# A change to a kernel

A Trainium2 kernel in raw Bass. Each change is traced through the code before it is run; then its result is given, and at the end why.

## The inputs

From the reference program:

~~~python
D_MODEL = 2048
BATCH = 1
SEQ = 256
DEPTH = 1
DEC_BATCH = 8
DEC_SEQ = 1
PAST_LEN = 2048
PAGE_SIZE = 128
A_HEADS = 4
A_DK = 128
A_DV = 128
A_WIDTH = A_HEADS * A_DV
B_HEADS = 8
B_DK = 128
B_DV = 128
B_WIDTH = B_HEADS * B_DV
C_BLOCKS = 8
C_WIDTH = 512
C_BLOCK = C_WIDTH // C_BLOCKS
RG_C = 8.0
CONV_W = 4
MIX_WIDTH = A_WIDTH + B_WIDTH + C_WIDTH
D_FF = -(-8 * D_MODEL // (3 * 256)) * 256
CHUNK = 64
NORM_EPS = 1e-6
L2_EPS = 1e-6
IN_SIZES = (A_HEADS * A_DK, A_HEADS * A_DK, A_WIDTH, A_WIDTH,
            B_HEADS * B_DK, B_HEADS * B_DK, B_WIDTH, B_WIDTH,
            B_HEADS, B_HEADS,
            C_WIDTH, C_WIDTH)
IN_TOTAL = sum(IN_SIZES)
kernel_name = "hybrid_hgrn2_gdn_rglru_decode_step"
~~~

The reference program's inputs, by name, type and shape:

~~~text
x_prompt: float32 [1, 256, 2048]
x_sample: float32 [8, 1, 2048]
state_hgrn: float32 [1, 8, 4, 128, 128]
state_gdn: float32 [1, 8, 8, 128, 128]
state_gdn_conv: float32 [1, 8, 3, 3072]
state_rglru_h: float32 [1, 8, 512]
state_rglru_conv: float32 [1, 8, 3, 512]
ln_mix_pre: float32 [1, 2048]
ln_mix_post: float32 [1, 2048]
ln_ffn_pre: float32 [1, 2048]
ln_ffn_post: float32 [1, 2048]
w_in: float32 [1, 2048, 7184]
w_out: float32 [1, 2048, 2048]
a_lb_logits: float32 [1, 512]
a_norm: float32 [1, 128]
b_conv_w: float32 [1, 4, 3072]
b_A_log: float32 [1, 8]
b_dt_bias: float32 [1, 8]
b_norm: float32 [1, 128]
c_conv_w: float32 [1, 4, 512]
c_conv_b: float32 [1, 512]
c_wa: float32 [1, 8, 64, 64]
c_ba: float32 [1, 512]
c_wx: float32 [1, 8, 64, 64]
c_bx: float32 [1, 512]
c_lam: float32 [1, 512]
w_gate: float32 [1, 2048, 5632]
w_up: float32 [1, 2048, 5632]
w_down: float32 [1, 5632, 2048]
~~~

## The kernel

This version passes the check below. Parts that the changes do not touch are left out, as marked.

~~~python
from contextlib import ExitStack
from math import log
import concourse.bass as bass
from concourse import mybir
F32 = mybir.dt.float32
F32R = mybir.dt.float32r
ALU = mybir.AluOpType
ACT = mybir.ActivationFunctionType
AX = mybir.AxisListType
ds = bass.ds
P = 128
L = 256
NB = 8
T = L + NB
# ... lines 15 to 26 left out
LEVELS = 7
CONVW = 4
XW = 3 + L + NB * CONVW
# ... lines 30 to 48 left out
def hybrid_layer(nc, x_prompt, x_sample, state_hgrn, state_gdn, state_gdn_conv, state_rglru_h, state_rglru_conv,
# ... lines 50 to 54 left out
    with ExitStack() as ctx:
        at = [16640]
        place = {}
        def put(name, shape, dt=F32, offset=None):
            size = 4
            for s in shape[1:]:
                size *= s
            if offset is None:
                offset = at[0]
                at[0] += -(-size // 32) * 32
            assert offset + size <= 229368, (name, offset + size)
            place[name] = offset
            return nc.alloc_sbuf_tensor_at(name, [*shape], dt, offset=offset)
# ... lines 68 to 75 left out
        masks = put("masks", [P, 1 + LEVELS, P])
# ... lines 77 to 81 left out
        ident = masks[:, 0, :]
        eps = consts[:, 0:1]
        overlay = at[0]
# ... lines 85 to 92 left out
        hist_b = put("hist_b", [P, NB, 3, 24])
        gates = put("gates", [P, 6, 4, 4])
        sgates = put("sgates", [P, 2, 4, 16])
        lamc = put("lamc", [P, 2, 4])
# ... lines 97 to 102 stand in the diff
        nrm = put("nrm", [P, 2, 2, T])
        oT = put("oT", [P, 2, T])
        nwT = put("nwT", [P, 2, P])
        decay = put("decay", [P, 4, P])
        eb = put("eb", [P, 4, P])
        kb = put("kb", [P, 4, P])
# ... lines 109 to 112 left out
        QK = put("QK", [P, 4, P])
        TT = put("TT", [P, 4, P])
        u = put("u", [P, 4, P])
        Ss = put("Ss", [P, 16, P])
# ... lines 117 to 120 left out
        TM = rsv[:, 512:1024].rearrange("p (x t) -> p x t", x=4)
        lev = put("lev", [P, LEVELS, 512], offset=place["decay"])
        prod = sqv[:, 0:1024].rearrange("p (l t) -> p l t", l=8)
        attT = TT
        qA = u[:, :, :].rearrange("p (j c) t -> p j (c t)", j=2)
        q_s = small[:, 2, :]
        v_s = small[:, 4, :]
        bA = sqv[:, 0:512].rearrange("p (x t) -> p x t", x=4)
# ... lines 129 to 134 stand in the diff
        wbd = put("wbd", [P, 2, 4, P])
        xtok = [put("xtok0", [P, D], offset=place["kb"]), put("xtok1", [P, D], offset=place["sq"]),
                put("xtok2", [P, D], offset=place["AT"])]
        xn = put("xn", [P, 3, D], offset=place["cat_hi"])
        hF = put("hF", [P, KT, T], offset=place["cat_hi"])
        stage = put("stage", [P, 8, P], offset=place["nrm"])
        bab = put("bab", [16, T], offset=place["decay"])
        gw = put("gw", [P, KT, 16], offset=place["cat_hi"] + 12 * D)
        gw_hi = put("gw_hi", [P, KT, 16], F32R, offset=place["cat_hi"] + 12 * D + 1024)
        gw_lo = put("gw_lo", [P, KT, 16], F32R, offset=place["cat_hi"] + 12 * D + 2048)
        xss = put("xss", [P, 2, 3], offset=place["decay"] + 3840)
        gt = put("gt", [P, 3, 16], offset=place["decay"] + 2048)
        zz = put("zz", [P, 6, 28], offset=place["decay"] + 2304)
        sel = put("sel", [8, 2, 8, 8], offset=place["decay"] + 3072)
        bcA = put("bcA", [P, 8], offset=place["decay"] + 3648)
        bcD = put("bcD", [P, 8], offset=place["decay"] + 3680)
        gb = put("gb", [P, 2, 16], offset=place["decay"] + 3712)
        mixg = put("mixg", [P, KT, T], offset=place["decay"])
        rows = put("rows", [P, 4, P], offset=place["sq"])
        hid_hi = put("hid_hi", [P, FT, T], F32R, offset=overlay)
        hid_lo = put("hid_lo", [P, FT, T], F32R, offset=overlay + FT * T * 4)
        after = overlay + 2 * FT * T * 4
        sqo = put("sqo", [P, 2, 2, T], offset=after)
        sacc = put("sacc", [P, 2, T], offset=after + 32 * T)
        sgate = put("sgate", [P, 2, T], offset=after + 16 * T)
        hidF = put("hidF", [P, 2, T], offset=after + 24 * T)
        ffg = put("ffg", [P, KT, T], offset=place["act_lo"])
        ytok = put("ytok", [P, 3, D], offset=overlay)
        ps = ctx.enter_context(nc.psum_tensor("ps", [P, 8, 512], F32))
        def acc(par):
            return ps[:, 2 * par:2 * par + 2, 0:T]
        def quad(bank):
            return ps[:, bank, :].rearrange("p (x t) -> p x t", x=4)
# ... lines 168 to 192 left out
        mx = {n: sem("mx_" + n) for n in (
# ... lines 194 to 202 left out
            "kb",
# ... lines 204 to 209 left out
            "at",
# ... lines 211 to 224 left out
            "oc",
            "ks",
            "qkp",
# ... lines 228 to 233 stand in the diff
            "osq",
            "oss",
            "oln",
# ... lines 237 to 243 left out
        a_ = {n: sem("ha_" + n) for n in (
# ... lines 245 to 257 left out
            "at",
# ... lines 259 to 282 left out
        def _(sp):
# ... lines 284 to 288 left out
            def load(c, slot, src, first=False):
                if not first:
                    sp.wait_ge(lo_done, c - RING + 1)
                sp.dma_start(raw[:, slot], src).then_inc(raw_in[slot], 16)
# ... lines 293 to 317 left out
            sp.dma_start(bcA[:, :], b_A_log.broadcast_to([P, 8])).then_inc(bc_in, 16)
            sp.dma_start(bcD[:, :], b_dt_bias.broadcast_to([P, 8])).then_inc(bc_in, 16)
# ... lines 320 to 347 left out
            for q in range(4):
                cols = slice(512 * q, 512 * q + 512)
                for t, n in enumerate((P, P, NB)):
                    dst = y_prompt[0, t * P:(t + 1) * P, cols] if t < 2 else y_sample[:, 0, cols]
# ... lines 352 to 355 left out
                    sp.dma_start(dst, ytok[0:n, t, cols]).then_inc(y_out, 16)
            sp.wait_ge(y_out, 16 * 12)
        @block.gpsimd
        def _(pool):
# ... lines 360 to 388 left out
            def history(n, slot, tile0, is_c=False):
                if not isinstance(n, int) or n > 0:
                    pool.wait_ge(conv_done, n)
                hv = params[:, C_HIST:C_HIST + 96].rearrange("p (b j k) -> p b j k", j=3, k=4) if is_c else hist_b
                wv = params[:, C_CONV:C_CONV + 16].rearrange("p (j k) -> p j k", k=4) if is_c else \
                    params[:, B_CONV:B_CONV + 96].rearrange("p (j k) -> p j k", k=24)
                for t in range(2):
                    dst = xraw[:, slot, t, 3 + L:XW].rearrange("p (b j) -> p b j", j=CONVW)
                    src = hv[:, :, :, ds(tile0 + t, 1)].rearrange("p b j o -> p b (j o)")
                    pool.tensor_copy(dst[:, :, 0:3], src).then_inc(hist_in, 1)
# ... lines 399 to 402 left out
            def states(n, k, src):
                if not isinstance(n, int) or n > 0:
                    pool.wait_ge(mx["st"], 64 * n)
                settled()
                for j in range(2):
# ... lines 408 to 414 stand in the diff
                    pool.dma_start(dst_s[0, :, ds(2 * k + j, 1)].rearrange("b o d e -> d (b o) e"),
                                   Ss[:, 8 * j:8 * j + 8, :]).then_inc(mx["st"], 16)
                    pool.dma_start(dst_p[0, 0, ds(2 * k + j, 1)].rearrange("o d e -> d (o e)"),
                                   S[:, j, 1, :]).then_inc(mx["st"], 16)
            def b_mixer(n, between=None):
                states(n, n, state_gdn)
                pool.wait_ge(mx["dec"], n + 1)
                pool.tensor_tensor(decay[:, :, :], decay[:, :, :],
                                   upper[:, :].unsqueeze(1).broadcast_to([P, 4, P]), ALU.mult).then_inc(mx["cau"], 1)
                pool.wait_ge(mx["at"], 2 * n + 2)
                for l in range(2, LEVELS + 1):
# ... lines 426 to 431 left out
                    pool.tensor_tensor(AL, AT[:, :, :], masks[:, l, :].unsqueeze(1).broadcast_to([P, 4, P]),
# ... lines 433 to 440 left out
            for w, src in enumerate((c_wa, c_wx)):
                for h in range(2):
                    pool.dma_start(wbd[64 * h:64 * h + 64, w, :, 64 * h:64 * h + 64],
                                   src[0, h:8:2].rearrange("n i j -> i n j")).then_inc(wbd_in, 16)
# ... lines 445 to 465 left out
            for b in range(NB):
                src = rows[24 * b:24 * b + 24, 1] if b < 5 else rows[24 * (b - 5):24 * (b - 5) + 24, 2]
                pool.dma_start(o_gconv_s[0, b, 2].rearrange("(k p) -> k p", p=P), src).then_inc(tl_out, 16)
# ... lines 469 to 478 left out
        def _(pe):
# ... lines 480 to 499 left out
            pe.transpose(ps[:, 6, 0:112], stage[0:112, 0], ident[0:112, 0:112]).then_inc(par0_pe, 1)
# ... lines 501 to 522 left out
            def turn_x(q):
# ... lines 524 to 527 left out
                for k in range(4):
                    last = pe.transpose(ps[:, TURN_BANKS[q % 3], k * P:k * P + n],
                                        xtok[t][0:n, (k0 + k) * P:(k0 + k) * P + P], ident[0:n, 0:n])
# ... lines 531 to 545 left out
            def turn_gates():
                pe.wait_ge(st_dve, 7)
                for t in range(3):
                    n = P if t < 2 else NB
                    last = pe.transpose(ps[0:n, 6, 16 * t:16 * t + 16], bab[0:16, t * P:t * P + n], ident[0:16, 0:16])
                last.then_inc(st_pe, 1)
            def gating():
                pe.wait_ge(st_dve, 31)
                g2 = gt[:, 0:2, 8:16]
# ... lines 555 to 560 stand in the diff
                    if not isinstance(n, int) or n > 0:
                        pe.wait_ge(mx["ors"], n)
                    for i in range(4):
                        last = pe.matmul(ps[:, 4 + i, 0:T], ones[:, :], sq[:, i], start=True, stop=True)
                    last.then_inc(mx["ss"], 1)
                if hp == 3:
                    pe.wait_ge(mx["ln"], n + 1)
                    pe.wait_ge(mx["pair"], 2 * n + 2)
                    for x in range(4):
                        pe.matmul(ps[:, 4, x * P:x * P + P], pair[:, F_G, x:x + 1].broadcast_to([P, P]), upper[:, :],
                                  start=True, stop=True)
                    for x in range(4):
                        pe.matmul(ps[:, 5, x * P:x * P + P], pair[:, F_BETA, x:x + 1].broadcast_to([P, P]), ident,
                                  start=True, stop=True)
                    for x in range(4):
                        last = pe.transpose(ps[:, 7, x * P:x * P + P],
                                            qkv[:, 2, x // 2, (x % 2) * P:(x % 2) * P + P], ident)
                    last.then_inc(mx["bc"], 1)
                if hp == 5:
                    pe.wait_ge(mx["nrm"], 2 * n + 2)
                    for x in range(4):
                        last = pe.transpose(ps[:, 6, x * P:x * P + P],
                                            nrm[:, 1, x // 2, (x % 2) * P:(x % 2) * P + P], ident)
                    last.then_inc(mx["tr"], 1)
                if 7 <= hp <= 10:
# ... lines 586 to 588 left out
                    for x in range(4 * hp - 28, 4 * hp - 24):
                        last = pe.matmul(ps[:, 7, 2 * x:2 * x + 2], Ss[:, x, :],
                                         nrm[:, :, x // 8, L + x % 8], start=True, stop=True)
                    if hp == 10:
                        last.then_inc(mx["ks"], 1)
                if hp == 6:
                    pe.wait_ge(mx["kb"], n + 1)
                    pe.wait_ge(mx["eb"], n + 1)
                    pe.wait_ge(mx["d"], 2 * n + 2)
                    for x in range(4):
                        kn = nrm[:, 1, x // 2, (x % 2) * P:(x % 2) * P + P]
                        pe.matmul(ps[:, 4, x * P:x * P + P], kn, kb[:, x, :], start=True, stop=True)
# ... lines 601 to 606 stand in the diff
                if 12 <= hp <= 23:
                    l = 2 + (hp - 12) // 2
                    if hp % 2 == 0:
                        pe.wait_ge(mx["al"], 6 * n + l - 1)
                        pe.wait_ge(mx["t"], 12 * n + 2 * l - 3)
                        for x in range(4):
                            last = pe.matmul(ps[:, 4, x * P:x * P + P], AL[:, x, :], TM[:, x, :], start=True, stop=True)
                        last.then_inc(mx["x"], 1)
                    else:
                        pe.wait_ge(mx["xc"], 6 * n + l - 1)
                        for x in range(4):
                            last = pe.matmul(ps[:, 5, x * P:x * P + P], XM[:, x, :], TT[:, x, :], start=True, stop=True)
                        if l == LEVELS - 1:
                            for x in range(4):
# ... lines 621 to 636 stand in the diff
                        pe.matmul(ps[:, 4, j * P:j * P + P], TT[:, 2 * j, :], vb[:, 2 * j, :], start=True, stop=True)
                    for j in range(2):
                        last = pe.matmul(ps[:, 5, j * P:j * P + P], kbe[:, 2 * j + 1, :], TT[:, 2 * j + 1, :],
# ... lines 640 to 647 left out
                if hp == 26:
                    pe.wait_ge(mx["s1c"], n + 1)
                    for j in range(2):
                        o = ps[:, 4, 256 + j * P:256 + j * P + P]
                        pe.matmul(o, TT[:, 2 * j + 1, :], vb[:, 2 * j + 1, :], start=True, stop=False)
                        last = pe.matmul(o, nwT[:, j, :], S[:, j, 0, :], start=False, stop=True)
                    last.then_inc(mx["u1"], 1)
                if hp == 27:
# ... lines 656 to 659 left out
                    for x in range(4):
                        o = ps[:, 6, x * P:x * P + P]
                        last = pe.matmul(o, u[:, x, :], QK[:, x, :], start=True, stop=(x % 2 == 0))
# ... lines 663 to 673 left out
            def a_step(hp, n, k):
                if hp == 8:
                    pe.wait_ge(a_["wp"], 2 * k + 1)
                    pe.wait_ge(mx["ors"], n)
                    for x in range(4):
                        pe.transpose(ps[:, 6, x * P:x * P + P], kend_f[:, x, :], ident)
                    for x in range(4):
# ... lines 681 to 705 stand in the diff
                    pe.matmul(ps[:, b0, 0:P], nrm[:, 0, x // 2, t], qA[:, x // 2, t], start=True, stop=True)
                    for l in range(1, LEVELS + 1):
                        w = lev[:, l - 1, x * P:x * P + P]
                        last = pe.matmul(ps[:, b0 + l // 4, (l % 4) * P:(l % 4) * P + P], w, w, start=True, stop=True)
                    last.then_inc(a_["at"], 1)
                if 24 <= hp <= 26:
                    if hp == 24:
                        pe.wait_ge(a_["pr"], 8 * k + 8)
                    for x in range((0, 6, 11)[hp - 24], (6, 11, 16)[hp - 24]):
                        last = pe.matmul(ps[:, 7, x:x + 1], Ss[:, x, :], q_s[:, x:x + 1], start=True, stop=True)
# ... lines 716 to 803 left out
            pe.transpose(ps[0:80, 6, 3 * P:4 * P], tc[:, 0:80], ident).then_inc(tl_pe, 1)
# ... lines 805 to 870 left out
        def _(act):
            def A(out, in_, f=ACT.Copy, **kw):
                return act.activation(out, in_, f, **kw)
# ... lines 874 to 931 left out
            def evac_conv(g, par, n, slot, tail, tile0):
                acc_ready(g)
                act.wait_ge(hist_in, 4 * n + 4)
                A(xraw[:, slot, :, 3:3 + L], acc(par)[:, :, 0:L]).then_inc(raw_q, 1)
                new = xraw[:, slot, :, 3 + L:XW].rearrange("p t (b j) -> p t b j", j=CONVW)[:, :, :, 3]
                A(new, acc(par)[:, :, L:T]).then_inc(raw_q, 1)
                A(tail[:, 0:11, ds(tile0, 2)], acc(par)[:, :, L - 3:T].rearrange("p t k -> p k t"))\
                    .then_inc(drained[par], 1)
            def silu_conv(n, which, f=ACT.Silu):
                act.wait_ge(conv_done, n + 1)
                A(qkv[:, which, :, 0:L], conv[:, :, 0:L], f).then_inc(silu_done, 1)
                A(qkv[:, which, :, L:T], conv[:, :, L + 3:CW:CONVW], f).then_inc(silu_done, 1)
# ... lines 944 to 949 stand in the diff
                last.then_inc(mx["sdec"], 1)
            def b_step(pos, n):
                first = isinstance(n, int) and n == 0
# ... lines 953 to 965 left out
                if pos == 2:
                    act.wait_ge(mx["d"], 2 * n + 1)
                    A(eb[:, :, :], quad(4), ACT.Exp).then_inc(mx["eb"], 1)
                if pos == 3:
                    act.wait_ge(mx["d"], 2 * n + 2)
                    A(decay[:, :, :], decay[:, :, :], ACT.Exp).then_inc(mx["dec"], 1)
                if 6 <= pos <= 11:
# ... lines 973 to 978 stand in the diff
                        act.wait_ge(mx["pair"], 2 * n + 2)
                    decay_states(n, pos - 6, spair[:, 0, :])
                if pos == 12:
                    act.wait_ge(mx["u0"], n + 1)
                    A(u[:, 0:4:2, :], quad(4)[:, 0:2]).then_inc(mx["u0c"], 1)
                    A(nwT[:, :, :], quad(5)[:, 0:2], scale=-1.0).then_inc(mx["u0c"], 1)
                    act.wait_ge(mx["s1"], n + 1)
                    A(S[:, :, 0, :], quad(6)[:, 0:2]).then_inc(mx["s1c"], 1)
                if pos == 13:
                    act.wait_ge(mx["u1"], n + 1)
                    A(u[:, 1:4:2, :], quad(4)[:, 2:4]).then_inc(mx["u1c"], 1)
                finish(pos, n)
            def finish(pos, n):
                if pos == 13:
                    act.wait_ge(mx["so"], n + 1)
                    A(oT[:, :, 0:L], ps[:, 6, :].rearrange("p (j t) -> p j t", j=2)).then_inc(mx["oc"], 1)
# ... lines 995 to 1004 left out
            def a_step(pos, n, k):
                if pos == 0:
# ... lines 1007 to 1009 left out
                    A(nrm[:, 1], qkv[:, 1], ACT.Abs).then_inc(a_["ln"], 1)
                    act.wait_ge(a_["ln"], 3 * k + 1)
                    A(nrm[:, 1], nrm[:, 1], ACT.Exp, scale=-1.0).then_inc(a_["ln"], 1)
                    act.wait_ge(a_["ln"], 3 * k + 2)
                    A(nrm[:, 1], nrm[:, 1], ACT.Ln, bias=1.0).then_inc(a_["ln"], 1)
                if pos == 1:
                    act.wait_ge(a_["lf"], 2 * k + 1)
                    A(small[:, 0, :].rearrange("p (j b) -> p j b", j=2), nrm[:, 1, :, L:T], ACT.Exp).then_inc(a_["fs"], 1)
                    act.wait_ge(a_["lf"], 2 * k + 2)
                    A(nrm[:, 0], nrm[:, 0], ACT.Exp).then_inc(a_["k"], 1)
                if pos in (3, 5):
                    h = slice(0, 4) if pos == 3 else slice(4, 7)
                    act.wait_ge(a_["d"], 14 * k + (8 if pos == 3 else 14))
                    A(lev[:, h], lev[:, h], ACT.Exp).then_inc(a_["e"], 1)
                if pos == 2:
                    act.wait_ge(a_["b"], 4 * k + 4)
                    for x in range(4):
                        A(kend_f[:, x, :], bA[:, x, :], ACT.Exp, scale=-1.0, bias=bA[:, x, P - 1:P]).then_inc(a_["ex"], 1)
                    A(nwT[:, :, :], bA[:, 1:4:2, :], ACT.Exp).then_inc(a_["ex"], 1)
                    A(small[:, 1, 0:4], bA[:, :, P - 1], ACT.Exp).then_inc(a_["ex"], 1)
                if pos == 4:
# ... lines 1031 to 1036 stand in the diff
                        act.wait_ge(a_["fs"], k + 1)
                    decay_states(n, pos - 4, small[:, 0, :])
                if pos == 12:
                    act.wait_ge(mx["s1"], n + 1)
                    A(S[:, :, 0, :], quad(4)[:, 0:2]).then_inc(mx["s1c"], 1)
                finish(pos, n)
            def round_(r, kind, prev, mixer):
                for pos in range(SLOTS):
# ... lines 1045 to 1059 left out
                    if kind == "b" and pos in (6, 10, 14):
                        if not isinstance(r, int) or r > 0:
                            act.wait_ge(mx["nrm"], 2 * r)
                            if pos == 14:
                                act.wait_ge(mx["us"], 6 * r)
# ... lines 1065 to 1080 left out
            def free_qkv(r, q):
                n = r - 1
                if n < B_ROUNDS:
                    act.wait_ge(mx["nrm"], 2 * n + 2)
                    if q == 2:
                        act.wait_ge(mx["us"], 6 * n + 6)
# ... lines 1087 to 1121 left out
            def rg_step(pos):
# ... lines 1123 to 1125 left out
                if pos == 1:
# ... lines 1127 to 1132 left out
                    for t in range(4):
                        A(ca[:, t], nrm[:, t // 2, t % 2], ACT.Exp, scale=lamc[:, 0, t:t + 1]).then_inc(c_["a"], 1)
                    for t in range(4):
                        A(cth[:, t], nrm[:, t // 2, t % 2], ACT.Tanh, scale=lamc[:, 1, t:t + 1]).then_inc(c_["a"], 1)
# ... lines 1137 to 1156 left out
            def out_norm(n, bank):
                act.wait_ge(o_pe, n + 1)
                A(rbc[:, :], ps[:, bank, 0:T], ACT.Ln, scale=1.0 / D, bias=eps).then_inc(o_r, 1)
# ... lines 1160 to 1220 left out
        def _(dve):
            mul, add, sub = ALU.mult, ALU.add, ALU.subtract
            tt, stt, tsc = dve.tensor_tensor, dve.scalar_tensor_tensor, dve.tensor_scalar
            def lo(c, slot):
                dve.wait_ge(hi_done, c + 1)
                tt(w_lo[:, slot], raw[:, slot], w_hi[:, slot].bitcast(F32), sub).then_inc(lo_done, 1)
            for i, (t, n) in enumerate(((2, NB), (0, P), (1, P))):
# ... lines 1228 to 1233 left out
            for q in range(4):
                if q < AHEAD:
                    lo(q, q)
                for k in range(4 * q, 4 * q + 4):
                    dve.wait_ge(xn_hi, k + 1)
                    stt(act_lo[:, k], ps[:, 2 + k % 4, 0:T], params[:, G_MIX_PRE + k:G_MIX_PRE + k + 1],
                        act_hi[:, k].bitcast(F32), mul, sub).then_inc(xn_lo, 1)
            dve.wait_ge(gw_s, 1)
            tt(gw_lo[:, :, :], gw[:, :, :], gw_hi[:, :, :].bitcast(F32), sub).then_inc(gw_s, 1)
            def parameters():
                dve.wait_ge(st_pe, 1)
                dve.tensor_copy(params[:, 112:PCOLS], ps[:, 6, 112:PCOLS]).then_inc(st_dve, 1)
                hv = hist_b[:, :, :, :].rearrange("p b j k -> p (b j k)")
                dve.tensor_copy(hv[:, 0:512], ps[:, 7, :]).then_inc(st_dve, 1)
                dve.tensor_copy(hv[:, 512:576], ps[:, 4, 0:64]).then_inc(st_dve, 1)
# ... lines 1249 to 1254 stand in the diff
                dve.wait_ge(raw_pe, q + 1)
                dve.tensor_copy(xT[:, k0:k0 + 4, t * P:t * P + n], quad(TURN_BANKS[q % 3])[:, :, 0:n])\
                    .then_inc(raw_cp, 1)
            def gating():
# ... lines 1259 to 1265 left out
                tt(z, gt[:, :, 8:16], bcD[:, :].unsqueeze(1).broadcast_to([P, 3, 8]), add)
# ... lines 1267 to 1273 left out
                link(tsc(zz[:, 2, :], zz[:, 1, :], 2.0, None, add))
# ... lines 1275 to 1278 left out
                for c in SERIES[1:-1]:
                    link(stt(zz[:, 4, :], zz[:, 4, :], c, zz[:, 3, :], add, mul))
                link(stt(zz[:, 4, :], zz[:, 4, :], 1.0, zz[:, 2, :], add, mul))
# ... lines 1282 to 1297 left out
            def gating_table():
                dve.wait_ge(st_act, 11)
                gbv = gb[:, :, :].rearrange("p a (c k j) -> p a c k j", c=2, k=4)
                for c in range(2):
                    gv = gates[:, :, :, c:4:2]
                    dve.tensor_copy(gv[:, F_B], gbv[:, 0, c])
                    tt(gv[:, F_KEND], gbv[:, 1, c], gbv[:, 0, c], sub).then_inc(st_dve, 1)
# ... lines 1305 to 1332 left out
            def b_step(pos, n):
# ... lines 1334 to 1340 left out
                if pos == 1:
                    dve.wait_ge(mx["rs"], n + 1)
                    rv = rs[:, :, :].rearrange("p (a j) t -> p a j t", a=2)
                    stt(nrm[:, 0], qkv[:, 0], float(P) ** -0.5, rv[:, 0], mul, mul).then_inc(mx["nrm"], 1)
                    tt(nrm[:, 1], qkv[:, 1], rv[:, 1], mul).then_inc(mx["nrm"], 1)
                if pos == 2:
                    dve.wait_ge(mx["bc"], n + 1)
                    dve.wait_ge(mx["pair"], 2 * n + 2)
                    dve.wait_ge(mx["nrm"], 2 * n + 2)
                    tt(decay[:, :, :], quad(4), up4(F_B), sub).then_inc(mx["d"], 1)
                    dve.wait_ge(mx["d"], 2 * n + 1)
                    tsc(decay[:, :, :], decay[:, :, :], 0.0, None, ALU.min).then_inc(mx["d"], 1)
                    kn = nrm[:, 1, :, 0:L]
                    tt(kb[:, :, :].rearrange("p (j c) t -> p j (c t)", j=2), kn,
                       ps[:, 5, :].rearrange("p (j t) -> p j t", j=2), mul).then_inc(mx["kb"], 1)
                    tt(vb[:, :, :], quad(7), up4(F_BETA), mul).then_inc(mx["tm"], 1)
                    dve.wait_ge(mx["tr"], n + 1)
                    tt(k_end[:, :, :], quad(6), up4(F_KEND), mul).then_inc(mx["tm"], 1)
                    tt(kbe[:, :, :], quad(6), up4(F_BETAEXP), mul).then_inc(mx["tm"], 1)
                if pos == 3:
                    dve.wait_ge(mx["eb"], n + 1)
                    tt(eb[:, :, :].rearrange("p (j c) t -> p j (c t)", j=2), nrm[:, 0, :, 0:L],
                       eb[:, :, :].rearrange("p (j c) t -> p j (c t)", j=2), mul).then_inc(mx["qe"], 1)
                    tt(small[:, 0, :].rearrange("p (j b) -> p j b", j=2), nrm[:, 0, :, L:T], nrm[:, 1, :, L:T], mul)\
                        .then_inc(mx["qkp"], 1)
                if pos == 4:
                    dve.wait_ge(mx["g"], n + 1)
                    dve.wait_ge(mx["cau"], n + 1)
                    tt(AT[:, :, :], quad(4), decay[:, :, :], mul).then_inc(mx["at"], 1)
                    dve.wait_ge(mx["at"], 2 * n + 1)
                    m1 = masks[:, 1, :].unsqueeze(1).broadcast_to([P, 4, P])
                    tt(AL, AT[:, :, :], m1, mul).then_inc(mx["qe"], 1)
                    dve.wait_ge(mx["qe"], 2 * n + 2)
                    tt(TT[:, :, :], ident.unsqueeze(1).broadcast_to([P, 4, P]), AL, sub).then_inc(mx["tt"], 1)
# ... lines 1375 to 1389 stand in the diff
                    kq = ps[:, 7, 0:32].rearrange("p (x two) -> p x two", two=2)
                    n5 = 6 * n
                    tt(small[:, 2, :], kq[:, :, 1], spair[:, 0, :], mul).then_inc(mx["us"], 1)
                    tt(small[:, 4, :], kq[:, :, 0], spair[:, 0, :], mul).then_inc(mx["us"], 1)
                    dve.tensor_copy(small[:, 5, :], ps[:, 7, 32:48]).then_inc(mx["us"], 1)
                    dve.wait_ge(mx["us"], n5 + 1)
                    v_s = qkv[:, 2, :, L:T]
                    j2 = lambda a: a.rearrange("p (j b) -> p j b", j=2)
                    tt(j2(small[:, 2, :]), v_s, j2(small[:, 2, :]), sub).then_inc(mx["us"], 1)
# ... lines 1399 to 1409 stand in the diff
                    after(mx["st"], 64 * n)
# ... lines 1411 to 1422 stand in the diff
                dve.wait_ge(mx["og"], 2 * n + 1)
                tt(oT[:, :, :], oT[:, :, :], qkv[:, 3], mul).then_inc(mx["og"], 1)
                dve.wait_ge(mx["og"], 2 * n + 2)
                dve.tensor_copy(cat_hi[:, ds(tile0, 2)], oT[:, :, :]).then_inc(mx["ohi"], 1)
                dve.wait_ge(mx["ohi"], n + 1)
                tt(cat_lo[:, ds(tile0, 2)], oT[:, :, :], cat_hi[:, ds(tile0, 2)].bitcast(F32), sub)\
                    .then_inc(mx["olo"], 1)
            def a_step(pos, n, k):
                if pos == 0:
                    dve.wait_ge(mx["so"], n)
                    dve.wait_ge(a_["ln"], 3 * k + 3)
                    dve.tensor_copy(qA, qkv[:, 0, :, 0:L]).then_inc(a_["q"], 1)
                    dve.tensor_copy(q_s.rearrange("p (j b) -> p j b", j=2), qkv[:, 0, :, L:T]).then_inc(a_["q"], 1)
                    dve.tensor_copy(v_s.rearrange("p (j b) -> p j b", j=2), qkv[:, 2, :, L:T]).then_inc(a_["q"], 1)
                    stt(nrm[:, 1], qkv[:, 1], 0.0, nrm[:, 1], ALU.min, sub).then_inc(a_["lf"], 1)
                    dve.wait_ge(a_["lf"], 2 * k + 1)
                    tt(nrm[:, 0], nrm[:, 1], qkv[:, 1], sub).then_inc(a_["lf"], 1)
# ... lines 1440 to 1445 stand in the diff
                    two = lambda a: a.rearrange("p (j c) t -> p j (c t)", j=2)
                    tt(two(kend_f), two(kend_f), nrm[:, 0, :, 0:L], mul).then_inc(a_["wp"], 1)
                    dve.wait_ge(a_["q"], 3 * k + 3)
                    tt(nwT[:, :, :], nwT[:, :, :], qA[:, :, P:L], mul).then_inc(a_["wp"], 1)
                if pos in (1, 2, 3):
                    dve.wait_ge(a_["b"], 4 * k + 4)
                    for l in ((0, 1, 2), (3, 4), (5, 6))[pos - 1]:
                        m = 1 << l
                        v = lambda a: a.rearrange("p (n h m) -> p n h m", h=2, m=m)
                        bv = v(sqv[:, 0:512])
                        mid = bv[:, :, 0, m - 1:m].broadcast_to([P, 256 // m, m])
# ... lines 1457 to 1463 stand in the diff
                    dve.wait_ge(a_["q"], 3 * k + 3)
                    for l in ((0,), (1, 2), (3, 4), (5, 6))[pos - 4]:
                        m = 1 << l
                        h = lambda a: a.rearrange("p (n h m) -> p n h m", h=2, m=m)
                        for half, src in ((0, nrm[:, 0]), (1, qA)):
                            for_j = lev[:, l].rearrange("p (j n h m) -> p j n h m", j=2, h=2, m=m)[:, :, :, half]
                            sv = src[:, :, 0:L].rearrange("p j (n h m) -> p j n h m", h=2, m=m)[:, :, :, half]
                            tt(for_j, for_j, sv, mul).then_inc(a_["w"], 1)
                if pos in (8, 9, 10, 11):
                    x = pos - 8
                    b0 = 4 + 2 * (x % 2)
                    dve.wait_ge(a_["at"], 4 * k + x + 1)
                    if x:
                        dve.wait_ge(a_["rd"], 4 * k + x)
                    for h in range(2):
                        tt(prod[:, 4 * h:4 * h + 4], quad(b0 + h), masks[:, 4 * h:4 * h + 4, :], mul)\
                            .then_inc(a_["pr"], 1)
                    dve.wait_ge(a_["pr"], 8 * k + 2 * x + 2)
                    dve.tensor_reduce(attT[:, x, :], prod.rearrange("p l t -> p t l"), AX.X, ALU.add)\
                        .then_inc(a_["rd"], 1)
                if pos == 13:
                    dve.wait_ge(mx["so"], n + 1)
                    dve.wait_ge(mx["st"], 64 * n)
                    for j in range(2):
                        stt(S[:, j, 1, :], S[:, j, 0, :], small[:, 1, 2 * j + 1:2 * j + 2], quad(5)[:, 2 + j],
                            mul, add).then_inc(mx["s2"], 1)
# ... lines 1490 to 1534 left out
            def add_squares(n, k):
# ... lines 1536 to 1538 left out
                tt(sacc[:, :, :], sacc[:, :, :], sqo[:, k % 2], add).then_inc(o_acc, 1)
            def rg_step(pos):
                if pos == 1:
# ... lines 1542 to 1545 left out
                    stt(cm[:, :, :], cm[:, :, :], 1.0, cth[:, :, :], add, mul).then_inc(c_["x"], 1)
                if pos == 3:
# ... lines 1548 to 1557 left out
                    tt(sq[:, :, L:T], ca[:, :, L:T], h0, mul).then_inc(c_["h"], 1)
                    dve.wait_ge(c_["h"], 2)
                    tt(sq[:, :, L:T], sq[:, :, L:T], cm[:, :, L:T], add).then_inc(c_["h"], 1)
# ... lines 1561 to 1566 left out
                    tt(cat_lo[:, 12:16], cm[:, :, :], cat_hi[:, 12:16].bitcast(F32), sub).then_inc(c_["lo"], 1)
# ... lines 1568 to 1591 left out
            def residual(t):
                h = slice(t, t + 2)
                tt(mixg[:, h], mixg[:, h], rbc[:, :].unsqueeze(1).broadcast_to([P, 2, T]), mul).then_inc(o_h, 1)
                dve.wait_ge(o_h, t + 1)
                tt(xT[:, h], xT[:, h], mixg[:, h], add).then_inc(o_h, 1)
# ... lines 1597 to 1606 left out
            def gate_scale(g, used, par=0):
# ... lines 1608 to 1610 left out
                tt(sgate[:, :, :], acc(par), rbc[:, :].unsqueeze(1).broadcast_to([P, 2, T]), mul).then_inc(drained[0], 1)
# ... lines 1612 to 1621 left out
            def hid_lo_(g):
                dve.wait_ge(ff_hi, g + 1)
                tt(hid_lo[:, ds(2 * g, 2)], hidF[:, :, :], hid_hi[:, ds(2 * g, 2)].bitcast(F32), sub).then_inc(nz_lo, 1)
            for i in range(1, 4):
# ... lines 1626 to 1628 left out
                tt(hF[:, 0:4], hF[:, 0:4], hF[:, 4 * i:4 * i + 4], add).then_inc(nz_acc, 1)
# ... lines 1630 to 1668 left out
            def scale(i):
                h = slice(2 * i, 2 * i + 2)
                tt(ffg[:, h], ffg[:, h], rbc[:, :].unsqueeze(1).broadcast_to([P, 2, T]), mul).then_inc(o_y, 1)
# ... lines 1672 to 1704 left out
~~~

## The check

Each version is built for the chip and then run in the instruction-level simulator with its race detector on. The run must end, and the outputs must be finite and agree with the reference within bounds. A version can fail by a data race, a semaphore race, a deadlock, NaN or inf, wrong values, a read of memory that it has not written, or a refusal by the build. The simulator fills memory that was never written with NaN and refuses most reads of bytes that still belong to an earlier tile.

## Change 1, to the kernel above

~~~diff
--- before.py
+++ after.py
@@ -97,6 +97,7 @@
         pair = put("pair", [P, 6, 4])
         spair = put("spair", [P, 2, 16])
         small = put("small", [P, 6, 16])
+        pick = put("pick", [P, 4])
         S = put("S", [P, 2, 2, P])
         sq = put("sq", [P, 4, T])
         rs = put("rs", [P, 4, T])
@@ -129,6 +130,14 @@
         kend_f = sqv[:, 512:1024].rearrange("p (x t) -> p x t", x=4)
         v_tm = rsv[:, 0:512].rearrange("p (x t) -> p x t", x=4)
         ke_tm = rsv[:, 512:1024].rearrange("p (x t) -> p x t", x=4)
+        k_rows = [put("kz_b", [P, 4, 8, 4], F32R, offset=place["decay"]),
+                  put("kz_a", [P, 4, 8, 4], F32R, offset=place["QK"])]
+        u_rows = [put("uz_b", [P, 4, 8, 4], F32R, offset=place["decay"] + 512),
+                  put("uz_a", [P, 4, 8, 4], F32R, offset=place["QK"] + 512)]
+        k_st = [put("kst_b", [P, P], F32R, offset=place["decay"] + 1024),
+                put("kst_a", [P, P], F32R, offset=place["QK"] + 1024)]
+        u_mv = [put("umv_b", [P, 4, P], F32R, offset=place["kb"]),
+                put("umv_a", [P, 4, P], F32R, offset=place["hist_b"])]
         ca = put("ca", [P, 4, T], offset=place["decay"])
         cth = put("cth", [P, 4, T], offset=place["decay"] + 4 * 4 * T)
         cm = put("cm", [P, 4, T], offset=place["decay"] + 8 * 4 * T)
@@ -228,6 +237,11 @@
             "qk",
             "us",
             "sdec",
+            "kz",
+            "uz",
+            "rw",
+            "kr",
+            "um",
             "ub",
             "sn",
             "os",
@@ -408,7 +422,7 @@
                     pool.dma_start(Ss[:, 8 * j:8 * j + 8, :],
                                    src[0, :, ds(2 * k + j, 1)].rearrange("b o d e -> d (b o) e")).then_inc(mx["ld"], 16)
             def store(n, k, dst_s, dst_p):
-                pool.wait_ge(mx["sn"], 16 * n + 16)
+                pool.wait_ge(mx["sn"], 4 * n + 4)
                 pool.wait_ge(mx["s2"], 2 * n + 2)
                 settled()
                 for j in range(2):
@@ -555,6 +569,22 @@
                 pe.matmul(ps[:, 6, 64:80], upper[:, :], g2, start=True, stop=True)
                 pe.matmul(ps[:, 6, 80:96], ones[:, :], g2, start=True, stop=True)
                 pe.matmul(ps[:, 6, 128:256], ones[0:8, :], sel[:, :, :, :], start=True, stop=True).then_inc(st_pe, 1)
+            def turn_rows(n, a, k_bank, u_bank):
+                pe.wait_ge(mx["kz"], 2 * n + 2)
+                pe.wait_ge(mx["uz"], 2 * n + 2)
+                for bank, src in ((k_bank, k_rows[a]), (u_bank, u_rows[a])):
+                    last = pe.transpose(ps[:, bank, 0:P],
+                                        src[:, :, :, :].bitcast(F32).rearrange("p g s i -> p (g s i)"), ident)
+                last.then_inc(mx["rw"], 1)
+            def outer(n, a, g):
+                if g == 0:
+                    pe.wait_ge(mx["kr"], n + 1)
+                    pe.wait_ge(mx["um"], n + 1)
+                else:
+                    pe.wait_ge(mx["sn"], 4 * n + g)
+                rows_g = slice(32 * g, 32 * g + 12)
+                pe.matmul(ps[:, 7, :], k_st[a][rows_g, :], u_mv[a][rows_g, :, :], start=True, stop=True)\
+                    .then_inc(mx["ub"], 1)
             def b_step(hp, n):
                 if hp == 1:
                     pe.wait_ge(mx["sq"], n + 1)
@@ -601,6 +631,9 @@
                         last = pe.matmul(ps[:, 5, x * P:x * P + P], kn,
                                          nrm[:, 0, x // 2, (x % 2) * P:(x % 2) * P + P], start=True, stop=True)
                     last.then_inc(mx["g"], 1)
+                if hp == 14:
+                    pe.wait_ge(mx["us"], 6 * n + 5)
+                    turn_rows(n, 0, 6, 7)
                 if hp == 11:
                     pe.wait_ge(mx["qkp"], n + 1)
                     pe.matmul(ps[:, 7, 32:48], ones[:, :], small[:, 0, :], start=True, stop=True).then_inc(mx["qk"], 1)
@@ -621,16 +654,8 @@
                                 last = pe.matmul(ps[:, 6, x * P:x * P + P], TT[:, x, :], XM[:, x, :],
                                                  start=True, stop=True)
                         last.then_inc(mx["p"], 1)
-                if hp in (15, 17, 19, 21):
-                    i = (hp - 15) // 2
-                    pe.wait_ge(mx["us"], 6 * n + 5)
-                    if i:
-                        pe.wait_ge(mx["sn"], 16 * n + 4 * i)
-                    for x in range(4):
-                        last = pe.matmul(ps[:, 7, x * P:x * P + P],
-                                         small[:, 3, 4 * i + x:4 * i + x + 1].broadcast_to([P, P]), ident,
-                                         start=True, stop=True)
-                    last.then_inc(mx["ub"], 1)
+                if hp in (16, 18, 20, 22):
+                    outer(n, 0, (hp - 16) // 2)
                 if hp == 24:
                     pe.wait_ge(mx["t"], 12 * n + 12)
                     for j in range(2):
@@ -681,25 +706,18 @@
                         last = pe.transpose(ps[:, 7, x * P:x * P + P],
                                             qkv[:, 2, x // 2, (x % 2) * P:(x % 2) * P + P], ident)
                     last.then_inc(a_["tr"], 1)
+                    turn_rows(n, 1, 5, 4)
                 if hp in (10, 12, 14, 16):
-                    i = (hp - 10) // 2
-                    if i:
-                        pe.wait_ge(mx["sn"], 16 * n + 4 * i)
-                    else:
+                    if hp == 10:
                         pe.wait_ge(a_["tm"], 2 * k + 2)
-                    for x in range(4):
-                        y = 4 * i + x
-                        last = pe.matmul(ps[:, 7, x * P:x * P + P],
-                                         v_s[:, y:y + 1].broadcast_to([P, P]), ident,
-                                         start=True, stop=True)
-                    last.then_inc(mx["ub"], 1)
+                    outer(n, 1, (hp - 10) // 2)
                 if hp in (16, 18, 20, 22):
                     x = (hp - 16) // 2
                     b0 = 4 + 2 * (x % 2)
                     if x == 0:
                         pe.wait_ge(a_["w"], 14 * k + 14)
                     if x == 1:
-                        pe.wait_ge(mx["sn"], 16 * n + 16)
+                        pe.wait_ge(mx["sn"], 4 * n + 4)
                     if x >= 2:
                         pe.wait_ge(a_["pr"], 8 * k + 2 * x - 2)
                     t = slice((x % 2) * P, (x % 2) * P + P)
@@ -944,6 +962,9 @@
             def evac_plain(g, par, which, f):
                 acc_ready(g)
                 A(qkv[:, which], acc(par), f).then_inc(drained[par], 1)
+            def stationary(n, a, bank):
+                act.wait_ge(mx["rw"], n + 1)
+                A(k_st[a][:, :], ps[:, bank, 0:P]).then_inc(mx["kr"], 1)
             def decay_states(n, i, factor):
                 for x in range(4 * i, 4 * i + 4):
                     last = A(Ss[:, x, :], Ss[:, x, :], scale=factor[:, x:x + 1])
@@ -973,6 +994,8 @@
                     l = pos - 4
                     act.wait_ge(mx["x"], 6 * n + l - 1)
                     A(XM, quad(4)).then_inc(mx["xc"], 1)
+                if pos == 7:
+                    stationary(n, 0, 6)
                 if 6 <= pos <= 9:
                     if pos == 6:
                         act.wait_ge(mx["ks"], n + 1)
@@ -1031,6 +1054,7 @@
                     act.wait_ge(a_["tr"], k + 1)
                     A(v_tm, quad(7)).then_inc(a_["tm"], 1)
                     A(ke_tm, quad(6)).then_inc(a_["tm"], 1)
+                    stationary(n, 1, 5)
                 if 4 <= pos <= 7:
                     if pos == 4:
                         act.wait_ge(mx["ld"], 32 * n + 32)
@@ -1249,6 +1273,7 @@
                 for i in range(3):
                     dve.memset(small[:, i, :], 0.0).then_inc(st_dve, 1)
                 dve.wait_ge(st_dve, 3)
+                dve.tensor_reduce(pick[:, :], ident.rearrange("p (a i) -> p i a", i=4), AX.X, ALU.add)
             def residual_copy(q):
                 t, k0 = q // 4, 4 * (q % 4)
                 n = P if t < 2 else NB
@@ -1375,15 +1400,8 @@
                     dve.wait_ge(mx["tt"], n + 1)
                     dve.transpose(TM, TT[:, :, :]).then_inc(mx["t"], 1)
                     tt(QK[:, :, :], quad(5), decay[:, :, :], mul).then_inc(mx["at"], 1)
-                if 6 <= pos <= 11:
-                    l = pos - 4
-                    dve.wait_ge(mx["p"], 6 * n + l - 1)
-                    if l == LEVELS - 1:
-                        tt(TM, TM, quad(6), sub).then_inc(mx["t"], 1)
-                    tt(TT[:, :, :], TT[:, :, :], quad(5), sub).then_inc(mx["t"], 1)
-                    if l < LEVELS - 1:
-                        dve.wait_ge(mx["t"], 12 * n + 2 * l - 2)
-                        dve.transpose(TM, TT[:, :, :]).then_inc(mx["t"], 1)
+                    dve.wait_ge(mx["at"], 2 * n + 2)
+                    split_k(n, 0, nrm[:, 1, :, L:T])
                 if pos == 6:
                     dve.wait_ge(mx["ks"], n + 1)
                     dve.wait_ge(mx["qk"], n + 1)
@@ -1399,11 +1417,23 @@
                     dve.wait_ge(mx["us"], n5 + 4)
                     tt(small[:, 3, :], small[:, 2, :], spair[:, 1, :], mul).then_inc(mx["us"], 1)
                     dve.wait_ge(mx["us"], n5 + 5)
+                    split_u(n, 0, small[:, 3, :])
                     tt(small[:, 5, :], small[:, 5, :], small[:, 3, :], mul).then_inc(mx["us"], 1)
                     dve.wait_ge(mx["us"], n5 + 6)
                     tt(oT[:, :, L:T], j2(small[:, 4, :]), j2(small[:, 5, :]), add).then_inc(mx["os"], 1)
-                if 7 <= pos <= 10:
-                    state_update(n, pos - 7, nrm[:, 1])
+                if 6 <= pos <= 11:
+                    l = pos - 4
+                    dve.wait_ge(mx["p"], 6 * n + l - 1)
+                    if l == LEVELS - 1:
+                        tt(TM, TM, quad(6), sub).then_inc(mx["t"], 1)
+                    tt(TT[:, :, :], TT[:, :, :], quad(5), sub).then_inc(mx["t"], 1)
+                    if l < LEVELS - 1:
+                        dve.wait_ge(mx["t"], 12 * n + 2 * l - 2)
+                        dve.transpose(TM, TT[:, :, :]).then_inc(mx["t"], 1)
+                if pos == 7:
+                    moving(n, 0, 7)
+                if 8 <= pos <= 11:
+                    state_update(n, pos - 8)
                 if pos == 13:
                     dve.wait_ge(mx["so"], n + 1)
                     dve.wait_ge(mx["s1c"], n + 1)
@@ -1411,12 +1441,29 @@
                     for j in range(2):
                         stt(S[:, j, 1, :], S[:, j, 0, :], pair[:, F_EEND, 2 * j + 1:2 * j + 2],
                             quad(5)[:, 2 + j], mul, add).then_inc(mx["s2"], 1)
-            def state_update(n, i, k_f):
+            def by_group(a):
+                return a.rearrange("p j (h i) -> p j h i", h=2)
+            def split_columns(n, dst, src, twice, once, name):
+                d = dst[:, :, :, :].rearrange("p (j h) s i -> p j h s i", j=2)
+                f = dst[:, :, :, :].bitcast(F32).rearrange("p (j h) s i -> p j h s i", j=2)
+                for t in twice:
+                    last = dve.tensor_copy(d[:, :, :, t], by_group(src))
+                last.then_inc(mx[name], 1)
+                dve.wait_ge(mx[name], 2 * n + 1)
+                tt(f[:, :, :, once], by_group(src), f[:, :, :, 0], sub).then_inc(mx[name], 1)
+            def split_k(n, a, src):
+                split_columns(n, k_rows[a], src, (0, 1), 2, "kz")
+            def split_u(n, a, src):
+                split_columns(n, u_rows[a], src.rearrange("p (j b) -> p j b", j=2), (0, 2), 1, "uz")
+            def moving(n, a, bank):
+                dve.wait_ge(mx["rw"], n + 1)
+                tt(u_mv[a][:, :, :], ps[:, bank, 0:P].unsqueeze(1).broadcast_to([P, 4, P]),
+                   pick[:, :].unsqueeze(2).broadcast_to([P, 4, P]), mul).then_inc(mx["um"], 1)
+            def state_update(n, i):
                 dve.wait_ge(mx["sdec"], 4 * n + i + 1)
                 dve.wait_ge(mx["ub"], 4 * n + i + 1)
-                for x in range(4 * i, 4 * i + 4):
-                    stt(Ss[:, x, :], ps[:, 7, (x % 4) * P:(x % 4) * P + P],
-                        k_f[:, x // 8, L + x % 8:L + x % 8 + 1], Ss[:, x, :], mul, add).then_inc(mx["sn"], 1)
+                g = slice(4 * i, 4 * i + 4)
+                tt(Ss[:, g, :], Ss[:, g, :], quad(7), add).then_inc(mx["sn"], 1)
             def finish(n, tile0, gain):
                 dve.wait_ge(mx["ors"], n + 1)
                 stt(oT[:, :, :], oT[:, :, :], params[:, gain:gain + 1], rs[:, 0:2], mul, mul).then_inc(mx["og"], 1)
@@ -1440,6 +1487,12 @@
                     for x in range(4):
                         dve.tensor_tensor_scan(bA[:, x, :], ones[:, :], nrm[:, 1, x // 2, (x % 2) * P:(x % 2) * P + P],
                                                0.0, mul, add).then_inc(a_["b"], 1)
+                if pos == 2:
+                    split_k(n, 1, nrm[:, 0, :, L:T])
+                    dve.wait_ge(a_["q"], 3 * k + 3)
+                    split_u(n, 1, v_s)
+                if pos == 4:
+                    moving(n, 1, 4)
                 if pos == 3:
                     dve.wait_ge(a_["ex"], 6 * k + 6)
                     dve.wait_ge(a_["k"], k + 1)
@@ -1457,7 +1510,7 @@
                         tt(v(lev[:, l])[:, :, 0], mid, bv[:, :, 0], sub).then_inc(a_["d"], 1)
                         tt(v(lev[:, l])[:, :, 1], bv[:, :, 1], mid, sub).then_inc(a_["d"], 1)
                 if 5 <= pos <= 8:
-                    state_update(n, pos - 5, nrm[:, 0])
+                    state_update(n, pos - 5)
                 if pos in (4, 5, 6, 7):
                     dve.wait_ge(a_["e"], 2 * k + (1 if pos < 6 else 2))
                     dve.wait_ge(a_["k"], k + 1)
~~~

### Trace

1. The hunks in order.
- `pick` [P, 4] is a new allocation.
- New F32R overlays: `kz_b`, `uz_b`, `kst_b` at `decay` +0, +512, +1024; `kz_a`, `uz_a`, `kst_a` at the same offsets of `QK`; `umv_b` on `kb`; `umv_a` on `hist_b`.
- New semaphores `kz`, `uz`, `rw`, `kr`, `um`.
- `store` waits `sn >= 4n+4`.
- PE gains `turn_rows` (two transposes, `rw`) and `outer` (one matmul into bank 7, `ub`).
- PE b hp 14: `turn_rows` into banks 6 and 7.
- PE b: the broadcast matmuls give way to `outer` at hp 16 to 22.
- PE a: `turn_rows` into banks 5 and 4 at hp 8, `outer` at hp 10 to 16, `sn` wait rescaled.
- ACT gains `stationary` (`kr`), called at b pos 7 and at a pos 4.
- DVE `parameters` reduces `ident` into `pick`.
- DVE b: `split_k` after the `QK` line; the `TT` block moves behind pos 6; `split_u`, `moving`, `state_update` at pos 8 to 11.
- DVE helpers; `state_update` becomes one add for each group.
- DVE a: splits at pos 2, `moving` at pos 4, `state_update` without `k_f`.

2. Sizes. Each `kz`/`uz` is 4·8·4·4 = 512 bytes a partition and `kst` is 512, so each trio takes 1536 of the 2048 bytes of `decay` or `QK`. `umv` is 2048 bytes; `kb` has 2048 and `hist_b` 8·3·24·4 = 2304. `pick` adds 32 bytes; the total cannot be formed.

3. Semaphore counts. `sn` now rises once for each `state_update`, 4 a round. `outer` with g = 1, 2, 3 waits 4n+1, 4n+2, 4n+3: for n = 0 the values 1, 2, 3, each posted by the add that read bank 7 before. `store` and the a-side x == 1 wait use 4n+4. `ub` still rises 4 a round, `kz` and `uz` 2, and `rw`, `kr`, `um` once, in both mixers. The counts agree for every n. Whether a left-out line still waits `sn` at 16n is not printed.

4. Who writes `k_rows` and `u_rows` before the first read? `d` and `f` have shape p, j (2), h (2), s (8), i (4). `split_k` writes `d[:, :, :, t]` for t in (0, 1), then `f[:, :, :, once]` with once = 2. `split_u` writes slots 0, 2, then 1. Slots s = 3 to 7 are never written: in each group g only 12 of 32 columns are filled.

5. The reader is `pe.transpose(ps[:, bank, 0:P], src[:, :, :, :].bitcast(F32).rearrange("p g s i -> p (g s i)"), ident)`, which reads all 128 columns. Are columns 12 to 31 of each group unwritten bytes? For `kz_b` they lie in `decay[:, 0, :]`, written as `decay` in the same round by `tt(decay, quad(4), up4(F_B), sub)`. For `uz_b` they lie in `decay[:, 1, :]`. The bytes are finite, but were written under the name `decay`, never under `kz_b` or `uz_b`. The check states that the simulator refuses most reads of bytes that still belong to an earlier tile. The passing overlays that are printed write first and then read: `lev` is filled by the `a_["d"]` subtractions before the Exp. Here 80 of 128 columns per tensor are read unfilled, on every schedule, at hp 14 of b round 0. No printed line clears them.

6. If that read were tolerated, would the values matter? After the transpose the stale columns become partitions 32g+12 to 32g+31. `stationary` and `moving` copy them, while `outer` contracts only `slice(32 * g, 32 * g + 12)`. They would not reach `Ss`. Row 4s+i pairs k (hi, hi, lo) with u (hi, lo, hi), and `pick[p, i]` is 1 where p mod 4 = i, so block i of bank 7 holds the outer product of state 4g+i. The arithmetic is right.

7. Does `split_k` overwrite `decay` too early? Its last readers are the `AT` and `QK` products on DVE; `dve.wait_ge(mx["at"], 2 * n + 2)` stands before `split_k` and covers both. The Pool masking finished before `cau`. `kst_b` is written by ACT after `rw`, which follows `kz`. Ordered.

8. `umv_b` over `kb`: PE read `kb` at hp 6, closed by `g`, which DVE awaited at pos 4. The next `kb` write at pos 2 of round n+1 follows the DVE wait `ub >= 4n+4`, so all four `outer` matmuls are complete.

9. Bank 7 in the b round. hp 14 overwrites columns 0 to 127 after `us >= 6n+5`. The three PSUM reads `kq[:, :, 1]`, `kq[:, :, 0]` and `ps[:, 7, 32:48]` are increments 1 to 3, counted by then. `outer` g = 0 waits `um`, posted by the read in `moving`. Bank 6: hp 14 follows the DVE pos 2 reads through `us`; the l = 6 write at hp 21 follows the `kr` wait of hp 16. No collision.

10. Deadlock in the b round? hp 12 and 13 give `p` = 6n+1. hp 14 needs `us` 6n+5 and `uz` 2n+2, both posted in DVE pos 6 before the moved block waits on `p`. hp 14 then waits `t >= 12n+3`, posted by that block. DVE pos 7 waits `p` 6n+2 (hp 15), then `rw` (hp 14). ACT pos 7 waits `x` and `rw`, both from hp 14. hp 16 needs `kr`, `um` and `t` 12n+5, all from pos 7. hp 22 needs `sn` 4n+3 from pos 10. No cycle appears.

11. The a round. DVE pos 2 runs `split_k(n, 1, nrm[:, 0, :, L:T])`. ACT pos 1 rewrites that tile in place: `A(nrm[:, 0], nrm[:, 0], ACT.Exp).then_inc(a_["k"], 1)`. The DVE wait `a_["k"] >= k + 1` stands at pos 3, after the split. The waits printed for pos 1 and 2 are on `a_["b"]`, on `a_["q"]` and, in `split_columns`, on `kz` and `uz`, all DVE's own counts. Nothing printed orders the read after the Exp, so a data race is likely here; lines 1440 to 1445 are only partly printed. The a rounds wait `ors >= n` and follow `B_ROUNDS` b rounds, so this comes after step 5. `kz_a` and `uz_a` repeat the step 5 read over `QK`.

12. Legality. `outer` at g = 3 starts both operands at partition 96; the Trainium skill, "TensorE: Matmul & The Clock Gate", allows tile rows at 0/32/64/96. Its output is 512 fp32, one bank. Successive row tiles on bank 7 are separated by `sn`. `moving` has one PSUM input. The `tt` in `split_columns` writes an F32R tensor through an F32 view that only a transpose reads; the Trainium skill does not say whether the build objects. `pick` carries no increment; its first read in `moving` follows many later awaited DVE counts, and whether the detector accepts that is not shown.

13. Ranking. A build refusal is possible but not shown. The first certain fault is the transpose in `turn_rows` at hp 14 of round 0, reading slots 3 to 7 of `kz_b` and `uz_b` that still belong to `decay`. The unordered read of `nrm[:, 0]` in the a round lies later. The forecast is a refused read of another tile's bytes.

Verdict before the run: it reads memory that it has not written, or goes out of bounds (chance of passing: 6 in 100).

### Result

The version passed the check.

## Why change 1 passed

A near version failed with a data race:

~~~text
PsumBankConflict: PSUM bank conflict (core 0): DVE READ(ps) and the earlier Activation READ(ps) both use PSUM bank 7, partitions 0-31, and nothing orders them: the earlier instruction is Activation instruction #99 and engine DVE is only synchronized with Activation instructions through #98.
Prior Instruction I-8565 : ACT Activation wait:S[mx_rw]>=1 out=[dt.float32r@kst_b_99_set:[[128, 128], [1, 128]]] in=[dt.float32@ps_set+3584:[[4096, 128], [1, 128]], 0, 1, 0] func=ActivationFunctionType.Copy  update:S[mx_kr]++1
[cut]
~~~

From that version to this one:

~~~diff
--- before.py
+++ after.py
@@ -570,9 +570,9 @@
                 pe.matmul(ps[:, 6, 80:96], ones[:, :], g2, start=True, stop=True)
                 pe.matmul(ps[:, 6, 128:256], ones[0:8, :], sel[:, :, :, :], start=True, stop=True).then_inc(st_pe, 1)
-            def turn_rows(n, a, bank):
+            def turn_rows(n, a, k_bank, u_bank):
                 pe.wait_ge(mx["kz"], 2 * n + 2)
                 pe.wait_ge(mx["uz"], 2 * n + 2)
-                for z, src in enumerate((k_rows[a], u_rows[a])):
-                    last = pe.transpose(ps[:, bank, z * P:z * P + P],
+                for bank, src in ((k_bank, k_rows[a]), (u_bank, u_rows[a])):
+                    last = pe.transpose(ps[:, bank, 0:P],
                                         src[:, :, :, :].bitcast(F32).rearrange("p g s i -> p (g s i)"), ident)
                 last.then_inc(mx["rw"], 1)
@@ -634,5 +634,5 @@
                 if hp == 14:
                     pe.wait_ge(mx["us"], 6 * n + 5)
-                    turn_rows(n, 0, 7)
+                    turn_rows(n, 0, 6, 7)
                 if hp == 11:
                     pe.wait_ge(mx["qkp"], n + 1)
@@ -707,5 +707,5 @@
                                             qkv[:, 2, x // 2, (x % 2) * P:(x % 2) * P + P], ident)
                     last.then_inc(a_["tr"], 1)
-                    turn_rows(n, 1, 4)
+                    turn_rows(n, 1, 5, 4)
                 if hp in (10, 12, 14, 16):
                     if hp == 10:
@@ -996,5 +996,5 @@
                     A(XM, quad(4)).then_inc(mx["xc"], 1)
                 if pos == 7:
-                    stationary(n, 0, 7)
+                    stationary(n, 0, 6)
                 if 6 <= pos <= 9:
                     if pos == 6:
@@ -1055,5 +1055,5 @@
                     A(v_tm, quad(7)).then_inc(a_["tm"], 1)
                     A(ke_tm, quad(6)).then_inc(a_["tm"], 1)
-                    stationary(n, 1, 4)
+                    stationary(n, 1, 5)
                 if 4 <= pos <= 7:
                     if pos == 4:
@@ -1458,5 +1458,5 @@
             def moving(n, a, bank):
                 dve.wait_ge(mx["rw"], n + 1)
-                tt(u_mv[a][:, :, :], ps[:, bank, P:2 * P].unsqueeze(1).broadcast_to([P, 4, P]),
+                tt(u_mv[a][:, :, :], ps[:, bank, 0:P].unsqueeze(1).broadcast_to([P, 4, P]),
                    pick[:, :].unsqueeze(2).broadcast_to([P, 4, P]), mul).then_inc(mx["um"], 1)
             def state_update(n, i):
~~~

The riskiest place is the pair of PSUM reads after `turn_rows`. `stationary` on ACT and `moving` on DVE each wait only `mx["rw"] >= n + 1`, so nothing orders one against the other. They are safe because they read different banks: `turn_rows(n, 0, 6, 7)` with `stationary(n, 0, 6)` and `moving(n, 0, 7)`, and `turn_rows(n, 1, 5, 4)` with `stationary(n, 1, 5)` and `moving(n, 1, 4)`.

The rule comes from the Trainium skill, "PSUM — Partial Sum Buffer": two engines on one bank and quadrant collide, read against read and at disjoint columns included. The message agrees.

The near version put both transposes into one bank, at `z * P:z * P + P`. I-8565 is `stationary(n, 0, 7)` in round 0: it waits `mx_rw>=1`, writes `kst_b` and reads offset 3584 = 7·512, bank 7. The DVE read is cut from the message; it is likely `moving`, on `ps[:, bank, P:2 * P]`.

Later matmuls into these banks follow the `kr` and `um` waits in `outer`. The unfilled slots 3 to 7 hold bytes already written as `decay` or `QK`, and `slice(32 * g, 32 * g + 12)` leaves them out of the contraction. A chip run: not run.

The trace in hindsight. Step 5 was right that "The bytes are finite, but were written under the name `decay`, never under `kz_b` or `uz_b`.", but went wrong in taking the refusal for certain: the check says that the simulator refuses most such reads, and this one, by `pe.transpose` in `turn_rows`, was not refused. With that read let through, the bytes finite, and step 6 showing them unused, their values could do no harm. Step 13 still called this fault "certain".

Step 11's race on `nrm[:, 0]` was not reported, although the passing version has those lines. The message counts synchronisation by ACT instruction number, so a wait on the increment of any later ACT activation would cover the Exp; such a wait is likely in lines left out. Step 11 was also wrong that "lines 1440 to 1445 are only partly printed": the hunk at 1440 prints all six, and among them the waits on `ex` and `k` stand only at pos 3, so the covering wait must lie elsewhere.

Step 9 wrote "No collision" without pairing the reads in `stationary` and `moving`, and never visited banks 5 and 4. The counts in steps 2, 3, 9 and 10 hold.

To carry over. When one PE increment releases PSUM readers on two engines, check that they read different banks or quadrants, or that one is ordered after the other, since disjoint columns do not separate them. In raw Bass overlays at fixed offsets, ask whether the bytes read were written, under which name they were written, since the simulator refuses most reads of bytes that still belong to an earlier tile, and whether they reach a result.
